# A change to a kernel

A Trainium2 kernel in raw Bass. Each change is traced through the code before it is run; then its result is given, and at the end why.

## The inputs

From the reference program:

~~~python
D_MODEL = 1024
BATCH = 1
SEQ = 512
DEPTH = 1
CHUNK = 64
D_MIX = D_MODEL
HEAD_DIM = 64
ATT_WIDTH = 3 * D_MIX // 8
ATT_HEADS = ATT_WIDTH // HEAD_DIM
ATT_PAST_CHUNKS = 8
ATT_BAND = (ATT_PAST_CHUNKS + 1) * CHUNK
REL_CLIP = 128
ML_WIDTH = 3 * D_MIX // 8
ML_HEADS = ML_WIDTH // HEAD_DIM
CONV_WIDTH = 4
GLA_WIDTH = D_MIX - ATT_WIDTH - ML_WIDTH
GLA_HEADS = 4
GLA_DV = GLA_WIDTH // GLA_HEADS
GLA_DK = GLA_DV // 2
GLA_KW = GLA_HEADS * GLA_DK
GLA_RANK = 16
GLA_TAU = 16.0
IN_SPLITS = (ATT_WIDTH, ATT_WIDTH, ATT_WIDTH, ATT_WIDTH,
             ML_WIDTH, ML_WIDTH, ML_WIDTH, ML_WIDTH, ML_HEADS, ML_HEADS, ML_WIDTH,
             GLA_KW, GLA_KW, GLA_WIDTH, GLA_RANK, GLA_WIDTH)
D_IN = sum(IN_SPLITS)
EPS = 1e-6
NEG = -1e30
DEPTH_2 = 2
MEM_LEN = 256
N_MIXERS = 3
N_MIX_HEADS = 12
MIX_WIDTH = N_MIX_HEADS * HEAD_DIM
N_MEM_HEADS = 4
MEM_WIDTH = N_MEM_HEADS * HEAD_DIM
OUT_WIDTH = MIX_WIDTH + MEM_WIDTH
Q_BLOCK = 128
MLA_Q_RANK = 256
MLA_KV_RANK = 128
def setup_inputs(seed=0):
    out = dict(first_inputs(seed))
    for name, value in second_inputs(seed + 1).items():
        if name != "x":
            out[name + "_2"] = value
    return out
def setup_inputs(seed=0):
    import zlib
    import numpy as np
    out = dict(_drawn_inputs(seed))
    spreads = {}
    factors = {'b_alpha': 3.353,
     'rel_bias': 8.0,
     'mem_norm_2': 8.0,
     'mem_q_gain_2': 8.0,
     'mem_k_gain_2': 8.0,
     'fox_q_gain_2': 3.997,
     'fox_k_gain_2': 4.813,
     'mla_qa_norm_2': 8.0,
     'mla_kva_norm_2': 5.508,
     'mla_q_gain_2': 8.0,
     'mla_k_gain_2': 8.0,
     'ffn_conv_b_2': 5.606}
    for name, (base, spread) in spreads.items():
        noise = np.random.default_rng([zlib.crc32(name.encode()), seed]).standard_normal(out[name].shape)
        drawn = base * np.exp(spread * noise) if base else spread * noise
        out[name] = jnp.asarray(drawn.astype(out[name].dtype))
    for name, factor in factors.items():
        out[name] = (out[name] * factor).astype(out[name].dtype)
    return out
~~~

## The kernel

This version passes the check below. Parts that the changes do not touch are left out, as marked.

~~~python
import itertools
from contextlib import ExitStack, contextmanager
import numpy as np
import concourse.bass as bass
from concourse import mybir
F32 = mybir.dt.float32
F32R = mybir.dt.float32r
BF16 = mybir.dt.bfloat16
I32 = mybir.dt.int32
ALU = mybir.AluOpType
ACT = mybir.ActivationFunctionType
AX = mybir.AxisListType.X
MUL, ADD, SUB, MAX, MIN = ALU.mult, ALU.add, ALU.subtract, ALU.max, ALU.min
P = 128
T = 512
D = 1024
# ... lines 17 to 29 left out
    def tm(key, name, l, c0, cols, step=384):
# ... lines 31 to 39 left out
    for part, (k0, kt) in enumerate(FV_K):
# ... lines 41 to 51 left out
        for part, (k0, kt) in enumerate(FV_K):
# ... lines 53 to 68 left out
OFFSET = {}
# ... lines 70 to 83 left out
        self.K, self.sem, self.n = K, sem, 0
    def up(self, *names, frees=(), by=1):
        self.n += by
        for name in names:
            assert self.K.counting or self.K.value[name] == (self, self.n), name
            self.K.value[name] = (self, self.n)
        for name in frees:
            self.K.freed.setdefault(name, {})[id(self)] = (self, self.n)
        return self.sem, by
    def last(self):
        return self, self.n
class Waits:
    def __init__(self, e, K):
        self.e, self.K, self.seen = e, K, {}
    def wait_ge(self, signal, value):
        if value > self.seen.get(id(signal), 0):
            self.seen[id(signal)] = value
            self.e.wait_ge(signal.sem, value)
class Ring:
    def __init__(self, K, buffers, place=None):
        self.K, self.buffers, self.place, self.n = K, buffers, {} if place is None else place, 0
        K.rings.append(self)
    def start(self):
        self.n = 0
        for b in self.buffers:
            b.holder = None
    def go_on_at(self, i):
        self.n = i
    def take(self, q, name):
        b = self.buffers[self.n % len(self.buffers)]
        self.n += 1
        self.place[name] = b
        return b.take(q, name)
    def __getitem__(self, name):
        return self.place.get(name, self.buffers[0]).t
class Buffer:
    def __init__(self, K, t, after=()):
        self.K, self.t, self.after, self.holder = K, t, after, None
    def take(self, q, name):
        if self.holder is not None:
            for signal, value in self.K.freed.get(self.holder, {}).values():
                q.wait_ge(signal, value)
            assert self.K.counting or self.holder in self.K.freed, (self.holder, name)
        else:
            for event in self.after:
                q.wait_ge(*self.K.at(event))
        self.holder = name
        return self.t
class Counted:
    def then_inc(self, sem, by):
        return self
class Counting:
    ins = Counted()
    def wait_ge(self, sem, value):
        pass
    def matmul(self, *a, **k):
        return self.ins
# ... lines 141 to 143 left out
class Kernel:
    def at(self, name):
        if self.counting:
            return self.value.get(name, (self.pe, 0))
        return self.value[name]
    def bank(self, name):
        return self.in_bank.get(name, self.RA.buffers[0]).t
    def col(self, name, i=0, n=P):
        a = VECS[name][0] + i
        return self.vc[0:n, a:a + 1]
# ... lines 154 to 161 left out
        kt, n = CHUNKS[key][3], CHUNKS[key][5]
        hi, lo = (w[i % 3][:, 0:kt * n].rearrange("p (k n) -> p k n", k=kt) for w in (self.whi, self.wlo))
# ... lines 164 to 173 left out
def sp_load(e, q, K):
    i = K.nload
    K.nload += 1
    key = K.order[i]
    w = CHUNKS[key][3] * CHUNKS[key][5]
    src = K.d["wts"][OFFSET[key]:OFFSET[key] + P * w].rearrange("(p w) -> p w", p=P)
    if i >= 3:
        q.wait_ge(*K.at(("wlo", i - 3)))
    e.dma_start(K.stage[i % 3][:, 0:w], src).then_inc(*K.wts_in[i % 3].up(("staged", i), by=16))
# ... lines 183 to 194 left out
    to = at + w // 4 if PIECES[g] else w
    return slice(at, to), to == w
def act_split(e, q, K, g):
    made = 0
    while due(K, K.nhi, g, made):
        i, made = K.nhi, made + 1
        p, last = piece(K, i, K.hi_at, g)
# ... lines 202 to 205 left out
        K.nhi, K.hi_at = (i + 1, 0) if last else (i, p.stop)
def dve_split(e, q, K, g):
    made = 0
    while due(K, K.nlo, g, made):
        i, made = K.nlo, made + 1
        p, last = piece(K, i, K.lo_at, g)
# ... lines 212 to 214 left out
        K.nlo, K.lo_at = (i + 1, 0) if last else (i, p.stop)
# ... lines 216 to 220 left out
    def __init__(self, gen, hi, lo, base=0):
        self.gen, self.hi, self.lo, self.base = gen, hi, lo, base
def pe_fm(e, q, K, key, x, kt, n, ring=None, rows=P, name=None, mid=None):
    i, hi, lo = K.chunk(q, *key)
# ... lines 225 to 232 left out
def pe_tm(e, q, K, key, g, x, tiles, cols, mid=None):
    outs = []
    i, hi, lo = K.chunk(q, key, g, 0)
# ... lines 236 to 246 left out
    i, hi, lo = K.chunk(q, key, g, 1)
# ... lines 248 to 255 left out
def pe_tiles(e, q, K, key, g, x, tiles, cols, extra=None, soon=False):
# ... lines 257 to 260 left out
        i, hi, lo = two[half]
# ... lines 262 to 279 left out
def pe_turn(e, q, K, name, src, tiles, ring=None):
# ... lines 281 to 284 left out
def act_hi(e, q, K, name, bank, hi, scale=None):
    n = hi.shape[-1]
    q.wait_ge(*K.at(bank))
    if scale is None:
        e.copy(hi, K.bank(bank)[:, 0:n]).then_inc(*K.act.up(name))
    else:
        e.activation(hi, K.bank(bank)[:, 0:n], ACT.Identity, scale=scale).then_inc(*K.act.up(name))
def dve_lo(e, q, K, name, bank, made, lo, hi, scale=None):
    n = hi.shape[-1]
    q.wait_ge(*K.at(made))
    if scale is None:
        e.tensor_tensor(lo, K.bank(bank)[:, 0:n], hi.bitcast(F32), SUB).then_inc(*K.dve.up(name, frees=[bank]))
    else:
        e.scalar_tensor_tensor(out=lo, in0=K.bank(bank)[:, 0:n], scalar=scale, in1=hi.bitcast(F32), op0=MUL,
                               op1=SUB).then_inc(*K.dve.up(name, frees=[bank]))
def act_rstd(e, q, K, name, o, i, n, frees=()):
    e.activation(o, i, ACT.Ln, scale=1.0 / n, bias=K.epsc[0:i.shape[0], 0:1]).then_inc(*K.act.up((name, "ln"), frees=frees))
    q.wait_ge(*K.at((name, "ln")))
    e.activation(o, o, ACT.Exp, scale=-0.5).then_inc(*K.act.up(name))
def act_token_squares(e, q, K, name, src, tiles, at, loaded):
    for c in range(tiles):
        for hf in range(2):
            t = K.tmp.take(q, (name, "junk", c, hf))
            q.wait_ge(*K.at((loaded, c)))
            e.activation(t[:], src[:, c, hf * 512:(hf + 1) * 512], ACT.Square,
                         accum_out=K.small[:, at + 2 * c + hf:at + 2 * c + hf + 1]).then_inc(
                *K.act.up((name, "sq", c, hf), frees=[(name, "junk", c, hf)]))
def dve_token_sums(e, q, K, name, tiles, at):
    q.wait_ge(*K.at((name, "sq", tiles - 1, 1)))
    s = K.small
    e.tensor_tensor(s[:, at + 16:at + 16 + tiles], s[:, at:at + 2 * tiles:2], s[:, at + 1:at + 2 * tiles:2],
                    ADD).then_inc(*K.dve.up((name, "sum")))
def act_evac(e, q, K, name, bank, o, i):
    q.wait_ge(*K.at(bank))
    e.copy(o, i).then_inc(*K.act.up(name, frees=[bank]))
def dve_evac(e, q, K, name, bank, o, i):
    q.wait_ge(*K.at(bank))
    e.tensor_copy(o, i).then_inc(*K.dve.up(name, frees=[bank]))
def pool_init(e, q, K):
    def mset(name, ap, v, after=None):
        if after:
            q.wait_ge(*K.at(after))
        q.wait_ge(*K.pool.last())
        e.memset(ap, v).then_inc(*K.pool.up(name))
# ... lines 329 to 333 left out
    mset("id0", K.ident[:], 0.0)
    sel("ident", K.ident[:], ALU.not_equal, 1.0, "id0")
    mset("epsc", K.epsc[:], EPS)
    mset("ones", K.ones[:], 1.0)
    mset("blk0", K.blk[:], 0.0)
    mset("blk1", K.blk[0:64, 0:64], 1.0, "blk0")
    mset("blk", K.blk[64:128, 64:128], 1.0)
# ... lines 341 to 347 stand in the diff
    yield
def act_init(e, q, K):
    e.preload_act_table_set(LOGEXP)
    yield
def dve_init(e, q, K):
    q.wait_ge(*K.at("ones"))
    q.wait_ge(*K.at("blk"))
    e.tensor_copy(K.blkr[:], K.blk[:]).then_inc(*K.dve.up("blkr"))
# ... lines 356 to 368 stand in the diff
        e.dma_start(K.U[:, hh, :], skew).then_inc(*K.bias_in.up(*["u_in"] * (hh == 5), by=16))
    e.dma_start(K.bg[0:64, :], K.d["b_gates"].rearrange("a n -> n a")).then_inc(*K.gates_in.up(by=16))
    e.dma_start(K.gml[:], K.d["ml_norm_g"][0:1, :].to_broadcast([P, 384])).then_inc(*K.gates_in.up(by=16))
    e.dma_start(K.wal[64:80, :], K.d["w_alpha"].rearrange("a r n -> (a r) n")).then_inc(*K.gates_in.up(by=16))
# ... lines 373 to 393 stand in the diff
        q.wait_ge(*K.at(("x_in", c)))
        if c:
# ... lines 396 to 429 stand in the diff
    yield from pe_tiles(e, q, K, "av", 0, x, 4, 384)
    for key in (("ak", 1), ("aq", 2), ("ak", 2)):
# ... lines 432 to 455 left out
    for c in range(4):
        q.wait_ge(*K.at(("gtok", c)))
# ... lines 458 to 475 left out
    yield from pe_tiles(e, q, K, "mo", 0, x, 4, 384, rows)
# ... lines 477 to 479 left out
    yield from pe_tiles(e, q, K, "mg", 0, x, 4, 384)
    fm(("gqk", 0))
    yield
    yield from pe_tiles(e, q, K, "gv", 0, x, 4, 256)
    fm(("gqk", 1))
    yield
    yield from pe_tiles(e, q, K, "ag", 0, x, 4, 384, soon=True)
    yield from pe_tiles(e, q, K, "gg", 0, x, 4, 256)
def gate_columns(K, c):
# ... lines 489 to 526 stand in the diff
    aqk(2)
    yield
    akk(2)
    yield
    for c in range(4):
        if c % 2 == 1:
            c -= 1
            b = ("mv", 0, "c", c)
            q.wait_ge(*K.at("gtok0"))
# ... lines 536 to 544 stand in the diff
    conv(3)
    conv_silu(0)
# ... lines 547 to 551 left out
    e.activation(K.gts[:], K.bank("gateT")[0:80, :], ACT.Identity, bias=K.bg[:, 0:1]).then_inc(
# ... lines 553 to 558 left out
    e.activation(K.em, K.em, ACT.Exp, scale=-1.0).then_inc(*K.act.up("em"))
    yield
# ... lines 561 to 567 stand in the diff
            conv_silu(4)
        if c == 2:
            t = K.tmp.take(q, "al")
            q.wait_ge(*K.at("alrow"))
            e.activation(t[:], K.bank("alrow")[:], ACT.Identity, bias=K.col("b_alpha")).then_inc(
# ... lines 573 to 577 left out
    conv(5)
    conv_silu(2)
# ... lines 580 to 635 stand in the diff
    aqk(2)
    yield
    akk(2)
    yield
    for c in range(4):
        if c % 2 == 1:
            b = ("mv", 0, "c", c)
            q.wait_ge(*K.at("gtok0"))
# ... lines 644 to 652 stand in the diff
    conv(3)
    conv_silu(0)
# ... lines 655 to 657 left out
    ones6 = K.ones[32:38, 0:1].to_broadcast([6, T])
    dve_log_sigmoid(e, q, K, "fr", K.fr, 6)
    e.tensor_tensor_scan(K.Fsum, ones6, K.fr, 0.0, MUL, ADD).then_inc(*K.dve.up("Fsum"))
    q.wait_ge(*K.at("Fsum"))
    q.wait_ge(*K.at("gts"))
    e.tensor_tensor(K.aj[0:6, :], K.gts[0:6, :], K.Fsum, SUB).then_inc(*K.dve.up("aj"))
    q.wait_ge(*K.at("aj"))
    e.tensor_tensor_scan(K.Am, K.ones[0:6, 0:1].to_broadcast([6, T]), K.aj[0:6, :], 0.0, MUL, MAX).then_inc(*K.dve.up("Am"))
    q.wait_ge(*K.at("Am"))
    e.tensor_tensor(K.em, K.Fsum, K.Am, ADD).then_inc(*K.dve.up("FA"))
# ... lines 668 to 674 left out
    e.tensor_tensor(K.amr[32:38, :], K.Am, K.amr[0:6, :].bitcast(F32), SUB).then_inc(*K.dve.up("amr"))
    q.wait_ge(*K.at("amr"))
    e.tensor_tensor(K.sela[:], K.ident[0:64, 0:6], K.ident[0:64, 32:38], ADD).then_inc(*K.dve.up("sela"))
    yield
    for c in range(4):
# ... lines 680 to 686 left out
        if c == 3:
# ... lines 688 to 691 left out
            e.tensor_tensor_scan(K.bT[:], K.ones[:, 0:1].to_broadcast([P, T]), al, 0.0, MUL, ADD).then_inc(
# ... lines 693 to 699 left out
    for c in range(4):
        t, b = K.tmp["mg", c][:, 0:384], ("mg", 0, "c", c)
        q.wait_ge(*K.at(("mo", "ln", c)))
# ... lines 703 to 732 stand in the diff
        for _ in range(n):
            yield
    q.wait_ge(*K.at("u_in"))
    q.wait_ge(*K.pool.last())
# ... lines 737 to 744 stand in the diff
    for c in range(4):
        q.wait_ge(*K.at("gains1"))
        q.wait_ge(*K.at(("G0", c)))
        q.wait_ge(*K.pool.last())
        e.tensor_tensor(K.G[:, c, :], K.G[:, c, :], K.gml[:], MUL).then_inc(*K.pool.up(("G", c)))
        yield
    yield from steps(6)
    for c in range(4):
        y = K.yt[:, c, 0:384]
        q.wait_ge(*K.at(("att", "fin", 2)))
        q.wait_ge(*K.at(("ag", "silu", c)))
# ... lines 756 to 758 left out
    for c in range(4):
        q.wait_ge(*K.at(("gg", "silu", c)))
        q.wait_ge(*K.pool.last())
        e.tensor_tensor(K.gg[:, c, :], K.gg[:, c, :], K.ggn[:], MUL).then_inc(*K.pool.up(("gg", c)))
        yield
def pool_masks(e, q, K):
    q.wait_ge(*K.at(("att", "fin", 2)))
# ... lines 766 to 786 left out
def sp_again(e, q, K):
# ... lines 788 to 790 left out
    e.dma_start(K.fgr[:], K.d["final_g"].rearrange("(a n) -> a n", a=1).to_broadcast([P, D])).then_inc(
# ... lines 792 to 794 left out
    for c in range(4):
        e.dma_start(K.xt[:, c, :], x[:, c, :]).then_inc(*K.again_in.up(*["x2_in"] * (c == 3), by=16))
    q.wait_ge(*K.at(("gl", "O", 3)))
    for c in range(2):
        e.dma_start(K.memt[:, c, :], mem[:, c, :]).then_inc(*K.mem_in[c].up(("mem_in", c), by=16))
# ... lines 800 to 805 left out
        self.tri, self.factor = tri, factor
class Attention:
    def __init__(self, name, heads, rings, P, pt, st, mx, rs, out, gen=None, y=None, given=None, pta=None, out_bank=lambda p: p % 2):
        self.name, self.heads, self.pt, self.st, self.mx, self.rs = name, heads, pt, st, mx, rs
        self.out, self.gen, self.y, self.P = out, gen, y, P
        self.S, self.T, self.O, self.R, self.S4 = rings
# ... lines 812 to 821 left out
        self.last = [max(t for t, item in enumerate(self.items) if item[0] // 2 == p) for p in range(len(heads) // 2)]
# ... lines 823 to 837 left out
        return self.last.index(t) if t in self.last else None
# ... lines 839 to 842 left out
def pe_att(e, q, K, A):
    N = len(A.items)
    def score(ts):
        at = [(t, A.items[t][1], A.heads[A.items[t][0]], A.n(t), (A.S4 if A.items[t][0] < 4 else A.S).take(q, (A.name, "S", t))) for t in ts]
# ... lines 847 to 883 left out
        at = ((h % 2) * 4 + i) * 64
# ... lines 885 to 891 left out
    for t in A.steps:
# ... lines 893 to 906 left out
        if A.prep(t):
            prep, which = A.prep(t)
            name, src, nz = prep(which)
# ... lines 910 to 918 left out
def act_att(e, q, K, A):
    N = len(A.items)
    def soft(t):
# ... lines 922 to 924 left out
        src = A.st[A.name, "s", t] if A.heads[h].bias else K.bank((A.name, "S", t))
        factor = 1.0
        if A.heads[h].factor:
            factor, made = A.heads[h].factor(i)
# ... lines 929 to 936 left out
    for t in A.steps:
# ... lines 938 to 943 left out
        if A.prep(t):
            prep, which = A.prep(t)
            name, scale, r = prep(which + "h")
# ... lines 947 to 956 left out
def dve_att(e, q, K, A):
# ... lines 958 to 987 left out
    for t in A.steps:
# ... lines 989 to 998 left out
        if A.prep(t - 1):
            prep, which = A.prep(t - 1)
            name, scale, r = prep(which + "h")
            hi, lo = K.mring[which][name]
            q.wait_ge(*K.at((name, "hi")))
            e.scalar_tensor_tensor(out=lo[:], in0=K.bank((name, "T"))[0:96, :], scalar=scale, in1=hi[:].bitcast(F32),
                                   op0=MUL, op1=SUB).then_inc(*K.dve.up((name, "lo"), frees=[(name, "T")]))
        for wait, tiles in ((6, (2, 3)), (5, (0, 1))):
# ... lines 1007 to 1025 left out
    e.activation(t, t, ACT.Exp, scale=-1.0).then_inc(*K.act.up((name, "exp")))
# ... lines 1027 to 1048 left out
        at = [(h, J, K.RS1.take(q, ("ml", "S", h, J))) for h, J in ml_pair(u)]
# ... lines 1050 to 1095 left out
def dve_ml(e, q, K):
    for u in range(ML_STEPS):
# ... lines 1098 to 1107 left out
        for h in range(6):
            if u == ml_out(h):
                ov = K.bank(("ml", "O", h))[:, 0:260].rearrange("p (i n) -> p i n", i=4)
                den = K.mden[:, h, :]
# ... lines 1112 to 1181 left out
        for b, sign in ((0, -1.0), (1, 1.0)):
# ... lines 1183 to 1199 left out
def pe_gla(e, q, K):
    def turn(at):
        for kt in TURNED.get(at, ()):
            q.wait_ge(*K.at(("ya", 3) if kt < 3 else ("ml", "y", 5)))
            pe_turn(e, q, K, ("yT", kt), lambda c: K.yt[:, c, kt * P:(kt + 1) * P], 4, K.RG)
    for at_i, li in enumerate(LEVELS):
# ... lines 1206 to 1211 left out
        if li != 1:
            banks = [K.RG.take(q, ("gl", "B", 1 if li == 0 else li, h)) for h in range(4)]
# ... lines 1214 to 1260 left out
    at = slice(32 * a, 32 * a + 32)
# ... lines 1262 to 1292 left out
def dve_masks(e, q, K):
    for li in (7, 2, 3, 4, 5, 6):
        if li < 7:
            q.wait_ge(*K.at(("msk", li)))
        src = K.msk[:, li - 2, :] if li < 7 else K.ident[:]
# ... lines 1298 to 1301 left out
    for kt in TURNED.get(at, ()):
        act_hi(e, q, K, ("y1", "hi", kt), ("yT", kt), K.yh[:, kt, :])
def turned_lo(e, q, K, at):
    for kt in TURNED.get(at, ()):
# ... lines 1306 to 1339 left out
    def last(i):
        q.wait_ge(*K.at(("gl", "r", i)))
        e.tensor_tensor(K.hg[:, i], K.hg[:, i], K.small[:, 64 + 4 * i:68 + 4 * i].unsqueeze(2).to_broadcast([P, 4, 64]),
                        MUL).then_inc(*K.dve.up(("gl", "n", i)))
        q.wait_ge(*K.at(("gl", "n", i)))
        q.wait_ge(*K.at(("gg", i)))
        e.tensor_tensor(K.yt[:, i, 768:1024], K.hg[:, i].rearrange("p h n -> p (h n)"), K.gg[:, i, :], MUL).then_inc(
            *K.dve.up(("gl", "y", i)))
# ... lines 1348 to 1363 left out
    for _ in LEVELS:
# ... lines 1365 to 1373 left out
        for kt in (6, 7):
# ... lines 1375 to 1390 left out
        for step, _ in enumerate(pe_tm(e, q, K, "wo1", gi, x, 4, n, turn_last if gi == 0 else None)):
# ... lines 1392 to 1405 left out
        for kt in range(4 * i, 4 * i + 4):
            turn(kt)
        yield
def act_wo1(e, q, K):
# ... lines 1410 to 1417 left out
    for kt in (6, 7):
        act_hi(e, q, K, ("y1", "hi", kt), ("yT", kt), K.yh[:, kt, :])
    yield
    for n, (gi, c) in enumerate(ITEMS):
# ... lines 1422 to 1428 left out
        if gi == 1:
            for kt in (2 * c, 2 * c + 1):
                q.wait_ge(*K.at(("memT", c)))
                e.activation(K.mh[:, kt, :], K.bank(("memT", c))[:, kt % 2 * 256:kt % 2 * 256 + 256], ACT.Identity,
                             scale=K.col("mem_norm", kt)).then_inc(*K.act.up(("m", "hi", kt)))
# ... lines 1434 to 1451 left out
        for kt in range(4 * i, 4 * i + 4):
# ... lines 1453 to 1461 left out
    for kt in (6, 7):
# ... lines 1463 to 1508 left out
        for kt in range(4 * i, 4 * i + 4):
# ... lines 1510 to 1525 left out
    hi, lo = parts[name, "parts"]
    q.wait_ge(*K.at((name, "hi")))
    q.wait_ge(*K.pool.last())
    e.tensor_tensor(lo[:], K.tmp[name][:], hi[:].bitcast(F32), SUB).then_inc(*K.pool.up((name, "lo"), frees=[name]))
def pe_sum_parts(e, q, K, parts, name, o, w, start, stop, made):
    hi, lo = parts[name, "parts"]
# ... lines 1532 to 1545 left out
    e.tensor_tensor(t[:], K.tmp["sq", s, 0][:] if k == 1 else t[:], K.tmp["sq", s, k][:], ADD).then_inc(
        *K.pool.up(("sq sum", s, k), frees=[("sq", s, n) for n in ((0, 1) if k == 1 else (k,))]))
# ... lines 1548 to 1561 left out
    name, at = GAINS[s]
    e.activation(K.xu[0][:, m, :], K.xT[:, m, :], ACT.Identity, scale=K.col(name, at + m)).then_inc(*K.act.up((("u", s), "hi", m)))
def dve_scaled(e, q, K, s, m):
    name, at = GAINS[s]
# ... lines 1566 to 1571 left out
    for n, key in enumerate(PAIRS[s]):
        i, hi, lo = K.chunk(q, *key)
# ... lines 1574 to 1583 left out
def act_norm(e, q, K, s, gen):
    rb = K.hold.take(q, ("rb", s))
# ... lines 1586 to 1604 left out
        e.scalar_tensor_tensor(out=t[:], in0=K.xT[:, k, :], scalar=K.col(gname, g0 + k), in1=K.hold["rb", s][:], op0=MUL,
                               op1=MUL).then_inc(*K.dve.up((gen, "n", k)))
# ... lines 1607 to 1609 left out
    for key in PAIRS[s]:
        q.wait_ge(*K.at(PAIRS[s][1]))
        e.tensor_tensor(divided(K, s, key), K.bank(key)[:], K.hold["rb", s][:], MUL).then_inc(
            *K.dve.up((key, "made"), frees=[key, ("rb", s)]))
# ... lines 1614 to 1622 left out
    at = FV[g][0] - 1536
    n = min(FV[g][1], 768 - at)
    return K.fv[:, c, at:at + n], n
def pe_fox(e, q, K):
    x = Parts("h2", K.hhi, K.hlo)
    def values(g, c, part, chunk):
        i, hi, lo = chunk
        k0, kt = FV_K[part]
# ... lines 1631 to 1637 left out
    def sums(j):
# ... lines 1639 to 1697 left out
        hi, lo, g = fox_out(K, j)
# ... lines 1699 to 1732 left out
        hi, lo, g = fox_out(K, j)
# ... lines 1734 to 1808 left out
        hi, lo, g = fox_out(K, j)
# ... lines 1810 to 1859 left out
        m, i, hi, lo, b = tile
# ... lines 1861 to 1906 left out
    up, down, (ahi, alo, cr) = f"up{l}", f"down{l}", K.ff[l]
# ... lines 1908 to 1935 left out
def act_ffn(e, q, K, l):
    up, down, (ahi, alo, cr) = f"up{l}", f"down{l}", K.ff[l]
# ... lines 1938 to 1943 left out
    def silu(ch):
# ... lines 1945 to 1987 left out
    up, down, (ahi, alo, cr) = f"up{l}", f"down{l}", K.ff[l]
# ... lines 1989 to 2029 left out
    up, down, (ahi, alo, cr) = f"up{l}", f"down{l}", K.ff[l]
# ... lines 2031 to 2126 left out
def pe_lat(e, q, K):
    x = Parts("h3", K.hhi, K.hlo)
    def sums(name, js, ring):
# ... lines 2130 to 2135 left out
        i, hi, lo = K.chunk(q, *key)
# ... lines 2137 to 2163 left out
def act_lat(e, q, K):
# ... lines 2165 to 2168 left out
    def norm(s, js):
        rb = K.hold.take(q, ("lrb", s))
# ... lines 2171 to 2246 left out
    hi, lo = K.lhi, K.llo
    for s in range(16):
        for c in tiles_at(j, "gq", s):
# ... lines 2250 to 2268 left out
    qt, kt = K.grp[j]
# ... lines 2270 to 2299 left out
def dve_group(e, q, K, j):
    qt, kt = K.grp[j]
    rq, rk = K.r16[:, 2 * j, :], K.r16[:, 2 * j + 1, :]
    def sums(name, r, c):
        q.wait_ge(*K.at((name, j, c, "sq")))
        e.tensor_reduce(r[:, 4 * c:4 * c + 4], K.tsq[name, j, c, "sq"][:, 0:384].rearrange("p (h n) -> p h n", h=4), AX,
                        ADD).then_inc(*K.dve.up((name, j, c, "sum"), frees=[(name, j, c, "sq")]))
# ... lines 2307 to 2321 left out
def pool_group(e, q, K, j):
    qt, kt = K.grp[j]
    cb = K.cosT[:].unsqueeze(2).to_broadcast([P, 4, 4, 16])
    sb = K.sinT[:].unsqueeze(2).to_broadcast([P, 4, 4, 16])
# ... lines 2326 to 2354 left out
    for _ in range(4):
        yield
    for h in range(4):
# ... lines 2358 to 2360 left out
        e.tensor_tensor(x, x, rk[:, h:16:4].unsqueeze(2).to_broadcast([P, 4, 96]), MUL).then_inc(
            *K.pool.up(("k", j, "normed", h)))
    yield
    for _ in range(3):
        yield
def mla_heads(K):
    def head(h):
# ... lines 2368 to 2378 left out
        return Head(lambda i: part("q", 0)[:, i * P:(i + 1) * P], lambda n: part("k", 0)[:, 0:n],
# ... lines 2380 to 2382 left out
                    factor=lambda i: (K.r16[:, 2 * j, 4 * i + h % 4:4 * i + h % 4 + 1], ("q", j, "r")))
    return [head(h) for h in range(12)]
def weave(*parts):
    at = [((i + 0.5) / n, k, name) for k, (name, n) in enumerate(parts) for i in range(n)]
# ... lines 2387 to 2434 left out
def run(e, q, K, signal, stages, ahead=None, behind=None):
    begun = {}
    for g, name in enumerate(SCHEDULE):
        K.step = g
# ... lines 2439 to 2454 left out
        assert next(stage, "end") == "end", name
def pe_program(e, K):
# ... lines 2457 to 2463 stand in the diff
        "group1": lambda: pe_group(e, q, K, 1, K.RH), "group2": lambda: pe_group(e, q, K, 2, K.RQ),
        "norm1": lambda: pe_norm(e, q, K, 1), "norm2": lambda: pe_norm(e, q, K, 2),
        "norm3": lambda: pe_norm(e, q, K, 3), "out0": lambda: pe_out(e, q, K, 0), "out1": lambda: pe_out(e, q, K, 1),
        "ffn0": lambda: pe_ffn(e, q, K, 0), "ffn1": lambda: pe_ffn(e, q, K, 1)})
def act_program(e, K):
    q = Waits(e, K)
    K.nhi = K.hi_at = 0
    run(e, q, K, K.act, {
        "init": lambda: act_init(e, q, K), "x": lambda: act_x(e, q, K), "den": lambda: act_den(e, q, K),
# ... lines 2473 to 2504 left out
def sp_program(e, K):
# ... lines 2506 to 2511 left out
    for m in (6, 7):
        q.wait_ge(*K.at(("stored", m)))
def memory(nc, K, ctx):
    def sb(name, shape, dt=F32, scope=ctx):
        return scope.enter_context(nc.sbuf_tensor(name, shape, dt))
# ... lines 2517 to 2527 left out
    banks = [Buffer(K, ctx.enter_context(nc.psum_tensor(f"bank{i}", [P, 512], F32))) for i in range(8)]
# ... lines 2529 to 2543 left out
    ctx.enter_context(nc.sbuf_tensor("phase", [P, 96], F32, align_bytes=512))
# ... lines 2545 to 2554 left out
    K.xT = sb("xT", [P, 8, T])
    K.tmp = ring("tmp", 5, [P, T])
    K.tmpd = Ring(K, [Buffer(K, b.t) for b in K.tmp.buffers[3:5]])
    with ExitStack() as s:
        K.amr = sb("amr", [64, T], F32R, s)
# ... lines 2560 to 2565 stand in the diff
        K.Am, K.fr = K.aj[32:38, :], K.gts[32:38, :]
        K.gml, K.ggn, K.wal = sb("gml", [P, 384], scope=s), sb("ggn", [P, 256], scope=s), sb("wal", [80, P], scope=s)
        K.sela = sb("sela", [64, 6], F32R, s)
        K.bg, K.acol, K.ecol = sb("bg", [80, 1], scope=s), sb("acol", [P, 4, 6], scope=s), sb("ecol", [P, 4, 6], scope=s)
# ... lines 2570 to 2576 stand in the diff
    with above(10240) as s:
        K.mh, K.ml = sb("mh", [P, 8, 256], F32R, s), sb("ml", [P, 8, 256], F32R, s)
        K.memt = sb("memt", [P, 2, D], scope=s)
    with above(10240) as s:
        K.ATT, K.gg = sb("ATT", [P, 4, 4, P], scope=s), sb("gg", [P, 4, 256], scope=s)
        K.AXT = [sb(f"AX{J}", [P, 4, (3 - J) * P], scope=s) for J in range(3)]
    with above(35328) as s:
        K.aqh, K.aql, K.akh, K.akl = (sb(n, [P, 3, T], F32R, s) for n in ("aqh", "aql", "akh", "akl"))
        K.av, K.U = sb("av", [P, 4, 384], scope=s), sb("U", [P, 6, 512], scope=s)
# ... lines 2586 to 2669 left out
def build(nc, d, out):
# ... lines 2671 to 2673 left out
    with ExitStack() as ctx:
        def signal(name):
            return Signal(K, ctx.enter_context(nc.semaphore(name)))
        K.pe, K.act, K.dve, K.pool = (signal(n) for n in ("product", "scalar_made", "vector_made", "pool_made"))
# ... lines 2678 to 2686 stand in the diff
                s.n = 0
            for r in K.rings:
# ... lines 2689 to 2694 left out
        with nc.Block() as block:
            @block.tensor
            def _(e):
                pe_program(e, K)
            @block.scalar
            def _(e):
                act_program(e, K)
            @block.vector
            def _(e):
                dve_program(e, K)
            @block.gpsimd
            def _(e):
                pool_program(e, K)
            @block.sync
            def _(e):
                sp_program(e, K)
def lay_out(inputs):
# ... lines 2712 to 2727 left out
    put("qa", a["mla_qa_norm_2"][0].reshape(2, P).T)
    put("kva", a["mla_kva_norm_2"].reshape(1, P).T)
    put("b_alpha", a["b_alpha"].reshape(1, P).T)
# ... lines 2731 to 2734 left out
    for l in range(2):
        put(f"cw{l}", a["ffn_conv_w_2"][l].reshape(3, 44, P).transpose(2, 1, 0).reshape(P, 132))
# ... lines 2737 to 2742 stand in the diff
        out[k] = a[k]
    return {k: np.ascontiguousarray(v) for k, v in out.items()}
# ... lines 2745 to 2755 left out
~~~

## The check

Each version is built for the chip and then run in the instruction-level simulator with its race detector on. The run must end, and the outputs must be finite and agree with the reference within bounds. A version can fail by a data race, a semaphore race, a deadlock, NaN or inf, wrong values, a read of memory that it has not written, or a refusal by the build. The simulator fills memory that was never written with NaN and refuses most reads of bytes that still belong to an earlier tile.

## Change 1, to the kernel above

~~~diff
--- before.py
+++ after.py
@@ -341,7 +341,6 @@
     mset("idb0", K.identb[:], 0.0)
     sel("identb", K.identb[:], ALU.not_equal, 1.0, "idb0")
     mset("zerob", K.zerob[:], 0.0)
-    mset("gtok0", K.gtok[:], 0.0)
     mset("bg0", K.bg[64:80, :], 0.0)
     mset("mk0", K.maskb[:], 0.0)
     sel("maskb", K.maskb[:], ALU.is_ge, NEG, "mk0")
@@ -356,13 +355,17 @@
     yield
 def sp_init(e, q, K):
     x = K.d["x"].rearrange("a (c p) n -> p (a c) n", p=P)
+    sp_load(e, q, K)
+    for j in range(4):
+        e.dma_start(K.xin[:, 2 * j:2 * j + 2, :], K.d["x_turned"][j]).then_inc(*K.turned_in[j].up(("xin", j), by=16))
+        if j == 0:
+            e.dma_start(K.vc[:], K.d["vecs"]).then_inc(*K.consts_in.up(by=16))
+            e.dma_start(K.fb[:], K.d["fox_b_f_2"].rearrange("a n -> n a")).then_inc(*K.consts_in.up("consts", by=16))
+        if j == 1:
+            sp_load(e, q, K)
+    sp_load(e, q, K)
     for c in range(4):
         e.dma_start(K.yt[:, c, :], x[:, c, :]).then_inc(*K.x_in[c].up(("x_in", c), by=16))
-        if c == 1:
-            e.dma_start(K.vc[:], K.d["vecs"]).then_inc(*K.consts_in.up(by=16))
-            e.dma_start(K.fb[:], K.d["fox_b_f_2"].rearrange("a n -> n a")).then_inc(*K.consts_in.up("consts", by=16))
-    for _ in range(3):
-        sp_load(e, q, K)
     for hh in range(6):
         src = K.d["rel_ext"][hh:hh + 1, 1:513]
         skew = bass.AP(tensor=src.tensor, offset=src.offset, ap=[[1, P], [1, 512]])
@@ -373,21 +376,30 @@
     e.dma_start(K.ggn[:], K.d["gla_norm_g"][0:1, :].to_broadcast([P, 256])).then_inc(*K.gates_in.up("gains1", by=16))
     yield
 def act_x(e, q, K):
+    yield
+    q.wait_ge(*K.at("consts"))
+    for kt in range(8):
+        q.wait_ge(*K.at(("xin", kt // 2)))
+        e.activation(K.hhi[:, kt, :], K.xin[:, kt, :], ACT.Identity, scale=K.col("norm_g", kt)).then_inc(
+            *K.act.up(("h1", "hi", kt)))
+    yield
+def dve_x(e, q, K):
+    yield
+    for kt in range(8):
+        q.wait_ge(*K.at(("h1", "hi", kt)))
+        e.scalar_tensor_tensor(out=K.hlo[:, kt, :], in0=K.xin[:, kt, :], scalar=K.col("norm_g", kt), in1=K.hhi[:, kt, :].bitcast(F32),
+                               op0=MUL, op1=SUB).then_inc(*K.dve.up(("h1", "lo", kt)))
+    yield
+def act_factors(e, q, K):
     q.wait_ge(*K.at("epsc"))
     for c in range(4):
         t = K.tmp.take(q, ("x", "junk", c))
         q.wait_ge(*K.at(("x_in", c)))
         e.activation(t[:], K.yt[:, c, 0:512], ACT.Square, accum_out=K.small[:, 2 * c:2 * c + 1]).then_inc(
             *K.act.up(("x", "sq", c), frees=[("x", "junk", c)]))
-        r = K.small[:, 16 + c:17 + c]
-        q.wait_ge(*K.at(("x", "sum", c)))
-        act_rstd(e, q, K, ("x_r", c), r, r, D)
-    yield
-    q.wait_ge(*K.at("consts"))
-    for kt in range(8):
-        act_hi(e, q, K, ("h1", "hi", kt), ("xT", kt), K.hhi[:, kt, :], K.col("norm_g", kt))
-    yield
-def dve_x(e, q, K):
+    q.wait_ge(*K.at(("x", "sums")))
+    act_rstd(e, q, K, "x_r", K.small[:, 16:20], K.small[:, 16:20], D)
+def dve_factors(e, q, K):
     s = K.small
     for c in range(4):
         xc = K.yt[:, c, 512:1024]
@@ -396,34 +408,36 @@
             q.wait_ge(*K.at(("x", "sq2", c - 1)))
         e.tensor_tensor_reduce(K.hold.buffers[0].t[:], xc, xc, 1.0, 0.0, MUL, ADD, s[:, 2 * c + 1:2 * c + 2]).then_inc(
             *K.dve.up(("x", "sq2", c)))
-        q.wait_ge(*K.at(("x", "sq2", c)))
-        q.wait_ge(*K.at(("x", "sq", c)))
-        e.tensor_tensor(s[:, 16 + c:17 + c], s[:, 2 * c:2 * c + 1], s[:, 2 * c + 1:2 * c + 2], ADD).then_inc(
-            *K.dve.up(("x", "sum", c)))
-        q.wait_ge(*K.at(("x_r", c)))
-        e.tensor_scalar(K.yt[:, c, :], K.yt[:, c, :], s[:, 16 + c:17 + c], None, MUL).then_inc(*K.dve.up(("yt", c)))
-    yield
-    for kt in range(8):
-        dve_lo(e, q, K, ("h1", "lo", kt), ("xT", kt), ("h1", "hi", kt), K.hlo[:, kt, :], K.hhi[:, kt, :],
-               K.col("norm_g", kt))
-    yield
-def pe_x(e, q, K):
+    q.wait_ge(*K.at(("x", "sq2", 3)))
+    q.wait_ge(*K.at(("x", "sq", 3)))
+    e.tensor_tensor(s[:, 16:20], s[:, 0:8:2], s[:, 1:8:2], ADD).then_inc(*K.dve.up(("x", "sums")))
+    q.wait_ge(*K.at("x_r"))
+    e.tensor_scalar(s[:, 20:24], s[:, 16:20], -1.0, None, MUL).then_inc(*K.dve.up("x_nr"))
+def pe_factors(e, q, K):
+    b = K.RG.take(q, "rb")
     q.wait_ge(*K.at("ident"))
-    yield
-    banks = [(K.RA if kt < 7 else K.STAT).take(q, ("xT", kt)) for kt in range(8)]
+    q.wait_ge(*K.at("x_r"))
     for c in range(4):
-        q.wait_ge(*K.at(("yt", c)))
-        for kt in range(8):
-            z = e.transpose(banks[kt][:, c * P:(c + 1) * P], K.yt[:, c, kt * P:(kt + 1) * P], K.ident[:])
-            if c == 3:
-                z.then_inc(*K.pe.up(("xT", kt)))
-    yield
+        z = e.matmul(b[:, c * P:(c + 1) * P], factor(K, c).to_broadcast([P, P]), K.ident[:], start=True, stop=True)
+    z.then_inc(*K.pe.up("rb"))
+def factor(K, c, sign=1):
+    return K.small[:, 16 + c:17 + c] if sign > 0 else K.small[:, 20 + c:21 + c]
+def act_factor_evac(e, q, K, name, bank, o, i, c):
+    q.wait_ge(*K.at("x_nr"))
+    q.wait_ge(*K.at(bank))
+    e.activation(o, i, ACT.Identity, scale=factor(K, c)).then_inc(*K.act.up(name, frees=[bank]))
+def dve_factor_evac(e, q, K, name, bank, o, i, c):
+    q.wait_ge(*K.at("x_nr"))
+    q.wait_ge(*K.at(bank))
+    e.tensor_scalar(o, i, factor(K, c), None, MUL).then_inc(*K.dve.up(name, frees=[bank]))
 def pe_den(e, q, K):
     x = Parts("h1", K.hhi, K.hlo)
     def fm(key):
         pe_fm(e, q, K, key, x, 8, T, K.RP)
     for key in (("aq", 0), ("ak", 0)):
         pe_fm(e, q, K, key, x, 8, T, K.RG)
+        if key[0] == "ak":
+            pe_factors(e, q, K)
         yield
     fm(("aq", 1))
     yield
@@ -489,38 +503,42 @@
     b, o = K.bank(("mv", 0, "c", c)), K.gtok[:, c, :]
     return [(o[:, 0:64].rearrange("p (g n) -> p g n", g=2)[:, :, 0:6], b[:, 384:396].rearrange("p (g n) -> p g n", g=2)),
             (o[:, 64:80], b[:, 396:412])]
-def act_sigmoid_ln(e, q, K, name, t, src, made):
+def act_sigmoid_ln(e, q, K, name, t, src, made, scale=-1.0):
     q.wait_ge(*K.at(made))
-    e.activation(t, src, ACT.Exp, scale=-1.0).then_inc(*K.act.up((name, "exp")))
+    e.activation(t, src, ACT.Exp, scale=scale).then_inc(*K.act.up((name, "exp")))
     q.wait_ge(*K.at((name, "exp")))
     e.activation(t, t, ACT.Ln, bias=1.0).then_inc(*K.act.up((name, "ln")))
-def act_sigmoid(e, q, K, name, t, src, made):
-    act_sigmoid_ln(e, q, K, name, t, src, made)
+def act_sigmoid(e, q, K, name, t, src, made, scale=-1.0):
+    act_sigmoid_ln(e, q, K, name, t, src, made, scale)
     q.wait_ge(*K.at((name, "ln")))
     e.activation(t, t, ACT.Exp, scale=-1.0).then_inc(*K.act.up((name, "sig")))
 def act_den(e, q, K):
     def aqk(i):
-        act_hi(e, q, K, ("aqh", i), ("aq", i), K.aqh[:, i, :], 0.125)
+        q.wait_ge(*K.at(("n", "aq", i)))
+        e.copy(K.aqh[:, i, :], K.nt["n", "aq", i][:]).then_inc(*K.act.up(("aqh", i)))
     def akk(i):
-        act_hi(e, q, K, ("akh", i), ("ak", i), K.akh[:, i, :])
+        q.wait_ge(*K.at(("n", "ak", i)))
+        e.copy(K.akh[:, i, :], K.nt["n", "ak", i][:]).then_inc(*K.act.up(("akh", i)))
     def conv(m):
         t = K.tmp.take(q, ("cv", m))
-        q.wait_ge(*K.at(("mqk", m)))
-        e.activation(t[:], K.bank(("mqk", m))[:], ACT.Identity, scale=K.col("conv_w", 4 * m + 3)).then_inc(
+        q.wait_ge(*K.at(("n", "mqk", m)))
+        e.activation(t[:], K.nt["n", "mqk", m][:], ACT.Identity, scale=K.col("conv_w", 4 * m + 3)).then_inc(
             *K.act.up(("cv", m, 0)))
     def conv_silu(m):
         t = K.tmp.take(q, ("ce", m))
         act_sigmoid(e, q, K, ("ce", m), t[:], K.tmp["cv", m][:], ("cv", m, 3))
     yield
+    act_factors(e, q, K)
+    yield
+    act_evac(e, q, K, "rfac", "rb", K.rb, K.bank("rb")[:])
     aqk(0)
     yield
     akk(0)
-    yield
     aqk(1)
     yield
     for c in range(4):
         if c % 2 == 0:
-            act_evac(e, q, K, ("av", c), ("av", 0, "c", c), K.av[:, c, :], K.bank(("av", 0, "c", c))[:, 0:384])
+            act_factor_evac(e, q, K, ("av", c), ("av", 0, "c", c), K.av[:, c, :], K.bank(("av", 0, "c", c))[:, 0:384], c)
         yield
     akk(1)
     yield
@@ -536,9 +554,9 @@
             q.wait_ge(*K.at("mva1"))
             q.wait_ge(*K.at(b))
             for n, (o, i) in enumerate(gate_columns(K, c)):
-                e.copy(o, i).then_inc(*K.act.up(("gtok", c) if n else ("gtok", c, 0)))
-            act_evac(e, q, K, ("mva", c), b, K.mva[:, c, :, 0:64],
-                     K.bank(b)[:, 0:384].rearrange("p (h n) -> p h n", h=6))
+                e.activation(o, i, ACT.Identity, scale=factor(K, c)).then_inc(*K.act.up(("gtok", c) if n else ("gtok", c, 0)))
+            act_factor_evac(e, q, K, ("mva", c), b, K.mva[:, c, :, 0:64],
+                            K.bank(b)[:, 0:384].rearrange("p (h n) -> p h n", h=6), c)
         yield
     conv(0)
     yield
@@ -561,7 +579,8 @@
     for c in range(4):
         b = ("mo", 0, "c", c)
         q.wait_ge(*K.at(b))
-        e.activation(K.G[:, c, :], K.bank(b)[:, 0:384], ACT.Exp, scale=-1.0).then_inc(*K.act.up(("mo", "exp", c), frees=[b]))
+        e.activation(K.G[:, c, :], K.bank(b)[:, 0:384], ACT.Exp, scale=factor(K, c, -1)).then_inc(
+            *K.act.up(("mo", "exp", c), frees=[b]))
         q.wait_ge(*K.at(("mo", "exp", c)))
         e.activation(K.G[:, c, :], K.G[:, c, :], ACT.Ln, bias=1.0).then_inc(*K.act.up(("mo", "ln", c)))
         if c == 0:
@@ -580,56 +599,70 @@
     yield
     for c in range(4):
         t = K.tmp.take(q, ("mg", c))
-        act_sigmoid_ln(e, q, K, ("mg", c), t[:, 0:384], K.bank(("mg", 0, "c", c))[:, 0:384], ("mg", 0, "c", c))
+        act_sigmoid_ln(e, q, K, ("mg", c), t[:, 0:384], K.bank(("mg", 0, "c", c))[:, 0:384], ("mg", 0, "c", c),
+                       factor(K, c, -1))
         q.wait_ge(*K.at(("mg", "both", c)))
         e.activation(t[:, 0:384], t[:, 0:384], ACT.Exp, scale=-1.0).then_inc(*K.act.up(("mg", "sig", c)))
         if c == 0:
             conv_silu(5)
         yield
-    q.wait_ge(*K.at(("att", "fin", 2)))
-    q.wait_ge(*K.at(("gqk", 0)))
-    e.activation(K.gq[:], K.bank(("gqk", 0))[:], ACT.Identity, scale=32 ** -0.5).then_inc(*K.act.up("gq", frees=[("gqk", 0)]))
     yield
     for c in range(4):
         if c % 2 == 0:
-            act_evac(e, q, K, ("gv", c), ("gv", 0, "c", c), K.gv[:, c, :], K.bank(("gv", 0, "c", c))[:, 0:256])
+            act_factor_evac(e, q, K, ("gv", c), ("gv", 0, "c", c), K.gv[:, c, :], K.bank(("gv", 0, "c", c))[:, 0:256], c)
         yield
     act_level(e, q, K, 8)
     yield
     for c in range(4):
         t = K.tmp.take(q, ("agt", c))
-        act_sigmoid(e, q, K, ("ag", c), t[:, 0:384], K.bank(("ag", 0, "c", c))[:, 0:384], ("ag", 0, "c", c))
+        act_sigmoid(e, q, K, ("ag", c), t[:, 0:384], K.bank(("ag", 0, "c", c))[:, 0:384], ("ag", 0, "c", c),
+                    factor(K, c, -1))
         yield
     for c in range(4):
         t = K.tmp.take(q, ("ggt", c))
-        act_sigmoid(e, q, K, ("gg", c), t[:, 0:256], K.bank(("gg", 0, "c", c))[:, 0:256], ("gg", 0, "c", c))
+        act_sigmoid(e, q, K, ("gg", c), t[:, 0:256], K.bank(("gg", 0, "c", c))[:, 0:256], ("gg", 0, "c", c),
+                    factor(K, c, -1))
         yield
 def dve_den(e, q, K):
+    def normed(key, i, scale):
+        t = K.nt.take(q, ("n", key, i))
+        q.wait_ge(*K.at("rfac"))
+        q.wait_ge(*K.at((key, i)))
+        e.scalar_tensor_tensor(out=t[:], in0=K.bank((key, i))[:], scalar=scale, in1=K.rb, op0=MUL, op1=MUL).then_inc(
+            *K.dve.up(("n", key, i), frees=[(key, i)]))
+        return t
     def aqk(i):
-        dve_lo(e, q, K, ("aql", i), ("aq", i), ("aqh", i), K.aql[:, i, :], K.aqh[:, i, :], 0.125)
+        t = normed("aq", i, 0.125)
+        q.wait_ge(*K.at(("aqh", i)))
+        e.tensor_tensor(K.aql[:, i, :], t[:], K.aqh[:, i, :].bitcast(F32), SUB).then_inc(
+            *K.dve.up(("aql", i), frees=[("n", "aq", i)]))
     def akk(i):
-        dve_lo(e, q, K, ("akl", i), ("ak", i), ("akh", i), K.akl[:, i, :], K.akh[:, i, :])
+        t = normed("ak", i, 1.0)
+        q.wait_ge(*K.at(("akh", i)))
+        e.tensor_tensor(K.akl[:, i, :], t[:], K.akh[:, i, :].bitcast(F32), SUB).then_inc(
+            *K.dve.up(("akl", i), frees=[("n", "ak", i)]))
     def conv(m):
-        b = K.bank(("mqk", m))
+        b = normed("mqk", m, 1.0)
         t = K.tmp["cv", m]
         for s in range(1, 4):
             q.wait_ge(*K.at(("cv", m, s - 1)))
             e.scalar_tensor_tensor(out=t[:, s:T], in0=b[:, 0:T - s], scalar=K.col("conv_w", 4 * m + 3 - s), in1=t[:, s:T],
-                                   op0=MUL, op1=ADD).then_inc(*K.dve.up(("cv", m, s), frees=[("mqk", m)] * (s == 3)))
+                                   op0=MUL, op1=ADD).then_inc(*K.dve.up(("cv", m, s), frees=[("n", "mqk", m)] * (s == 3)))
     def conv_silu(m):
         q.wait_ge(*K.at((("ce", m), "sig")))
         e.tensor_tensor(K.cqk[:, m, :], K.tmp["cv", m][:], K.tmp["ce", m][:], MUL).then_inc(
             *K.dve.up(("cqk", m), frees=[("cv", m), ("ce", m)]))
     yield
+    dve_factors(e, q, K)
+    yield
     aqk(0)
     yield
     akk(0)
-    yield
     aqk(1)
     yield
     for c in range(4):
         if c % 2 == 1:
-            dve_evac(e, q, K, ("av", c), ("av", 0, "c", c), K.av[:, c, :], K.bank(("av", 0, "c", c))[:, 0:384])
+            dve_factor_evac(e, q, K, ("av", c), ("av", 0, "c", c), K.av[:, c, :], K.bank(("av", 0, "c", c))[:, 0:384], c)
         yield
     akk(1)
     yield
@@ -644,9 +677,9 @@
             q.wait_ge(*K.at("mva1"))
             q.wait_ge(*K.at(b))
             for n, (o, i) in enumerate(gate_columns(K, c)):
-                e.tensor_copy(o, i).then_inc(*K.dve.up(("gtok", c) if n else ("gtok", c, 0)))
-            dve_evac(e, q, K, ("mva", c), b, K.mva[:, c, :, 0:64],
-                     K.bank(b)[:, 0:384].rearrange("p (h n) -> p h n", h=6))
+                e.tensor_scalar(o, i, factor(K, c), None, MUL).then_inc(*K.dve.up(("gtok", c) if n else ("gtok", c, 0)))
+            dve_factor_evac(e, q, K, ("mva", c), b, K.mva[:, c, :, 0:64],
+                            K.bank(b)[:, 0:384].rearrange("p (h n) -> p h n", h=6), c)
         yield
     conv(0)
     yield
@@ -703,30 +736,37 @@
         q.wait_ge(*K.at((("mg", c), "ln")))
         e.tensor_tensor(t, t, K.G[:, c, :], ADD).then_inc(*K.dve.up(("mg", "both", c)))
         q.wait_ge(*K.at(("mg", "sig", c)))
-        e.tensor_tensor(K.G[:, c, :], K.bank(b)[:, 0:384], t, MUL).then_inc(*K.dve.up(("G0", c), frees=[b, ("mg", c)]))
+        e.scalar_tensor_tensor(out=K.G[:, c, :], in0=K.bank(b)[:, 0:384], scalar=factor(K, c), in1=t, op0=MUL, op1=MUL).then_inc(
+            *K.dve.up(("G0", c), frees=[b, ("mg", c)]))
         if c == 0:
             conv_silu(5)
         yield
+    q.wait_ge(*K.at(("att", "fin", 2)))
+    q.wait_ge(*K.at(("gqk", 0)))
+    e.scalar_tensor_tensor(out=K.gq[:], in0=K.bank(("gqk", 0))[:], scalar=32 ** -0.5, in1=K.rb, op0=MUL, op1=MUL).then_inc(
+        *K.dve.up("gq", frees=[("gqk", 0)]))
     yield
     for c in range(4):
         if c % 2 == 1:
-            dve_evac(e, q, K, ("gv", c), ("gv", 0, "c", c), K.gv[:, c, :], K.bank(("gv", 0, "c", c))[:, 0:256])
+            dve_factor_evac(e, q, K, ("gv", c), ("gv", 0, "c", c), K.gv[:, c, :], K.bank(("gv", 0, "c", c))[:, 0:256], c)
         yield
     q.wait_ge(*K.at(("att", "fin", 2)))
-    dve_evac(e, q, K, "gk", ("gqk", 1), K.gk[:], K.bank(("gqk", 1))[:])
+    q.wait_ge(*K.at(("gqk", 1)))
+    e.tensor_tensor(K.gk[:], K.bank(("gqk", 1))[:], K.rb, MUL).then_inc(*K.dve.up("gk", frees=[("gqk", 1)]))
     dve_level(e, q, K, 8)
     yield
     for c in range(4):
         t, b = K.tmp["agt", c][:, 0:384], ("ag", 0, "c", c)
         q.wait_ge(*K.at((("ag", c), "sig")))
-        e.tensor_tensor(t, K.bank(b)[:, 0:384], t, MUL).then_inc(*K.dve.up(("ag", "silu", c), frees=[b]))
+        e.scalar_tensor_tensor(out=t, in0=K.bank(b)[:, 0:384], scalar=factor(K, c), in1=t, op0=MUL, op1=MUL).then_inc(
+            *K.dve.up(("ag", "silu", c), frees=[b]))
         yield
     for c in range(4):
         b = ("gg", 0, "c", c)
         q.wait_ge(*K.at(("ml", "y", 5)))
         q.wait_ge(*K.at((("gg", c), "sig")))
-        e.tensor_tensor(K.gg[:, c, :], K.bank(b)[:, 0:256], K.tmp["ggt", c][:, 0:256], MUL).then_inc(
-            *K.dve.up(("gg", "silu", c), frees=[b, ("ggt", c)]))
+        e.scalar_tensor_tensor(out=K.gg[:, c, :], in0=K.bank(b)[:, 0:256], scalar=factor(K, c), in1=K.tmp["ggt", c][:, 0:256],
+                               op0=MUL, op1=MUL).then_inc(*K.dve.up(("gg", "silu", c), frees=[b, ("ggt", c)]))
         yield
 def pool_den(e, q, K):
     def steps(n):
@@ -737,8 +777,11 @@
     e.memset(K.U[0:64, :, 0:64], NEG).then_inc(*K.pool.up("U"))
     q.wait_ge(*K.pool.last())
     e.memset(K.mva[:, :, :, 64:65], 1.0).then_inc(*K.pool.up("mva1"))
-    for c in range(4):
-        q.wait_ge(*K.at(("yt", c)))
+    q.wait_ge(*K.at(("h1", "hi", 7)))
+    q.wait_ge(*K.at(("h1", "lo", 7)))
+    q.wait_ge(*K.pool.last())
+    e.memset(K.gtok[:], 0.0).then_inc(*K.pool.up("gtok0"))
+    q.wait_ge(*K.at(("x", "sq2", 3)))
     q.wait_ge(*K.pool.last())
     e.memset(K.amr[:].bitcast(F32), 0.0).then_inc(*K.pool.up("amr0"))
     yield from steps(25)
@@ -2457,7 +2500,7 @@
     q = Waits(e, K)
     K.nchunk = 0
     run(e, q, K, K.pe, {
-        "x": lambda: pe_x(e, q, K), "den": lambda: pe_den(e, q, K), "att": lambda: pe_att(e, q, K, K.att),
+        "den": lambda: pe_den(e, q, K), "att": lambda: pe_att(e, q, K, K.att),
         "ml": lambda: pe_ml(e, q, K), "gla": lambda: pe_gla(e, q, K), "wo1": lambda: pe_wo1(e, q, K), "fox": lambda: pe_fox(e, q, K),
         "foxatt": lambda: pe_att(e, q, K, K.foxatt), "lat": lambda: pe_lat(e, q, K),
         "mlaatt": lambda: pe_att(e, q, K, K.mlaatt), "group0": lambda: pe_group(e, q, K, 0, K.RH),
@@ -2560,6 +2603,8 @@
     K.hold = ring("hold", 1, [P, T])
     K.kmn, K.kmg, K.vmem = sb("kmn", [P, 2, 256]), sb("kmg", [P, 2, 256]), sb("vmem", [P, 2, 256])
     K.yt = K.xT[:].rearrange("p a b -> p (a b)").rearrange("p (c n) -> p c n", c=4)
+    K.rb = K.kmn[:].rearrange("p a b -> p (a b)")
+    K.nt = Ring(K, [Buffer(K, K.vmem[:].rearrange("p a b -> p (a b)"))])
     K.Fsum = K.em = K.kmg[0:6].rearrange("p a b -> p (a b)")
     with above(0) as s:
         K.bT, K.gts, K.aj = sb("bT", [P, T], scope=s), sb("gts", [80, T], scope=s), sb("aj", [38, T], scope=s)
@@ -2570,7 +2615,10 @@
         K.mden, K.nref = sb("mden", [P, 6, 4], scope=s), sb("nref", [P, 3], scope=s)
         mx, rs = sb("att_mx", [P, 6, 4], scope=s), sb("att_rs", [P, 6, 4], scope=s)
     with above(10240) as s:
-        K.mva, K.cqk = sb("mva", [P, 4, 6, 65], scope=s), sb("cqk", [P, 6, T], scope=s)
+        K.mva = sb("mva", [P, 4, 6, 65], scope=s)
+        with ExitStack() as s2:
+            K.xin = sb("xin", [P, 8, T], scope=s2)
+        K.cqk = sb("cqk", [P, 6, T], scope=s)
         with ExitStack() as s2:
             K.gtok = sb("gtok", [P, 4, 80], scope=s2)
         K.G = sb("G", [P, 4, 384], scope=s)
@@ -2678,9 +2726,10 @@
         K.wts_in = [signal(f"staged{i}") for i in range(3)]
         K.consts_in, K.bias_in, K.gates_in = signal("consts_in"), signal("bias_in"), signal("gates_in")
         K.again_in, K.late_in = signal("again_in"), signal("late_in")
+        K.turned_in = [signal(f"turned_in{j}") for j in range(4)]
         K.x_in, K.mem_in = [signal(f"x_in{c}") for c in range(4)], [signal(f"mem_in{c}") for c in range(2)]
         K.stored = [signal("stored0"), signal("stored1")]
-        signals = [K.pe, K.act, K.dve, K.pool, K.consts_in, K.bias_in, K.gates_in, K.again_in, K.late_in, *K.wts_in, *K.x_in, *K.mem_in, *K.stored]
+        signals = [K.pe, K.act, K.dve, K.pool, K.consts_in, K.bias_in, K.gates_in, K.again_in, K.late_in, *K.wts_in, *K.x_in, *K.turned_in, *K.mem_in, *K.stored]
         memory(nc, K, ctx)
         def start():
             for s in signals:
@@ -2737,6 +2786,7 @@
         put(f"cb{l}", a["ffn_conv_b_2"][l].reshape(44, P).T)
     rel = a["rel_bias"][0]
     out = {"pos": a["positions_2"].reshape(4, P).T, "wts": np.concatenate(parts), "vecs": vec,
+           "x_turned": a["x"][0].T.reshape(4, 2, P, T).transpose(0, 2, 1, 3),
            "rel_ext": np.concatenate([rel, np.repeat(rel[:, 256:257], 640 - 257, axis=1)], axis=1)}
     for k in ("x", "mem_2", "fox_b_f_2", "b_gates", "ml_norm_g", "gla_norm_g", "w_alpha", "final_g",
               "mla_q_gain_2", "mla_k_gain_2"):
~~~

### Trace

**Step 1. The hunks.**
- pool_init: the `gtok0` memset goes.
- sp_init: four DMAs `x_turned` → `K.xin` on four new semaphores; weight loads and constants reordered.
- act_x/dve_x: hi and lo parts come from `xin`, unscaled by the row norm. pe_x is gone.
- act/dve/pe_factors: sums, `x_r` in `small[:,16:20]`, `x_nr` in 20:24, bank "rb" from RG.
- act_den/dve_den: each projection is multiplied by the factor, through `K.rb` (in `kmn`), the ring `K.nt` (one buffer, in `vmem`), or `factor(K, c)`. `gq` moves from ACT to DVE.
- pool_den: `gtok0` moves here; `amr0` waits on `("x","sq2",3)`.
- memory: `xin` inside a closed scope after `mva`. build: semaphores. lay_out: `x_turned`.

**Step 2. Layout of the turned input.** `a["x"][0].T` is [1024,512]; reshaped to (4,2,128,512) and transposed to (4,128,2,512), so entry j,p,b,t is feature 256j+128b+p. `xin[:, 2j:2j+2, :]` receives [128,2,512], so `xin[p,kt,t]` is feature 128kt+p, as norm_g's column kt expects. ACT waits `("xin", kt // 2)`: kt=0 on j=0, kt=3 on j=1, kt=7 on j=3. Each has its own semaphore at 16, so no increments mix. `consts` is the second increment, at 32, and completes only when both DMAs have landed.

**Step 3. What do xin's bytes share?** From `above(10240)`: mva is 4·6·65·4 = 6240 bytes, to 16480; xin is 16384, to 32864. The regions at 35328 (aqh, U) lie above it. On its bytes lie, among others, cqk (12288 bytes, to 28768), then gtok (1280) and, in part, G (6144, to 34912). Could the old gtok memset have collided with the DMA? It has left pool_init. The new one follows waits on `("h1","hi",7)` and `("h1","lo",7)`, so both readers of xin have completed. The gtok writers still wait on `gtok0`. cqk is written by DVE after waits on ACT results derived from PE products of h1, hence after every xin read; G is written by ACT from bank "mo", which needs the same parts. The above(0) tensors sum to under 10 KB, clear of this.

**Step 4. Hold and amr.** DVE's junk goes to `K.hold.buffers[0]`, allocated once amr's scope has closed, so it may share amr's bytes. The junk writes moved later, into den. `amr0` now waits on `("x","sq2",3)`, the last junk write, and the writes are chained by `("x","sq2",c-1)`. Covered.

**Step 5. Factor arithmetic.** Column 2c is ACT's accumulation, 2c+1 DVE's. DVE waits `sq2,3` and `sq,3`; both queues complete in order. `s[:,0:8:2]` and `s[:,1:8:2]` are four columns each. ACT waits `sums`, runs Ln in place, waits, then Exp(-0.5). PE waits `x_r`. The stationary operand is r_k broadcast over m, the moving one identity, so out[m,n] = r_n. Four column blocks fill 512 columns, each with start=True; none accumulates, so the clearing of bits in the bank, as the Trainium skill's PSUM page describes, harms nothing. The `z.then_inc` sits on the last matmul, and matmuls complete in order.

**Step 6. Can taking bank "rb" lock?** RG holds aq0 and ak0, whose banks are freed by `normed`, which waits on `rfac`, which needs rb. With only two RG buffers this would be a cycle. But pe_gla takes four RG names in one list, `for h in range(4)`, before producing into any of them; that needs four buffers. rb is the third take. No cycle here. RG's later rotation moves by one; holders are tracked per buffer, and the ring lists are left out.

**Step 7. Stage alignment.** act_x and dve_x keep two yields. In act_den the opening had four yields: start, after aqk0, akk0, aqk1; it now has start, after factors, aqk0, akk0+aqk1, again four. dve_den matches. PE step 1 (ak0, factors) needs nothing later than ACT and DVE step 1, which wait on x_in. PE's "x" is no longer in its dictionary; run's lookup is left out, but PE's printed keys already lack "init".

**Step 8. The nt ring.** One buffer. First trip: DVE takes for aq0, writes, ACT copies to aqh0, DVE waits `aqh`, subtracts, and frees. The next take, ak0, waits on that free event. For mqk, ACT reads it for cv 0; DVE shift 1 waits on it, and shift 3 frees. Last trip, conv(5): the same. Does the new ACT wait on DVE make a cycle? Everything ahead of `normed` in DVE's conv(m) waits only on ACT work that is ahead of ACT's conv(m), since act_den and dve_den go through the same steps in the same order. The tmp take is also ahead. No cycle.

**Step 9. Is every projection scaled exactly once?** aq, ak, mqk: `normed`, before the conv's token shift. av, mva, gate columns, gv: factor evacuations. mo and mg: exponent scale −r, with G0 multiplied by +r. ag, gg: −r in the sigmoid and +r on the product. gq, gk: rb. The rebinding `c -= 1` in act_den precedes `factor(K, c)`. gateT and alrow derive from scaled gtok. All are covered once.

**Step 10. Operands and waits.** STT takes one PSUM tensor, a [P,1] pointer or an immediate, and one SBUF tensor; legal, and every SBUF tensor starts at partition 0. ACT's uses of `factor(K,c,-1)` carry no wait, but ACT has passed `x_nr` at av tile 0. DVE's rb reads follow `rfac`. kmn and vmem are used by the memory part; its writers are not printed, though memt is loaded only after ("gl","O",3). Do other den-time users touch small 16:24? The printed GLA ones are at 64 and up; the `at` of the token squares is left out.

**Step 11. gq on DVE.** It waits on `("att","fin",2)`, in the last mg trip's following step. If DVE itself made that event later in its own order, this would hang; SCHEDULE and dve_att's end are left out. gk on DVE carries the same wait a few steps later, and pool's ya too. No printed line shows the cycle. Consumers wait on the name "gq", which DVE now raises.

**Step 12. Weighing.** No fault is established. The riskiest new access is the xin/gtok overlap, closed by the two `q.wait_ge(*K.at(("h1", ..., 7)))` lines before the memset. The remaining doubt is gq's place on DVE and late users of `small`. The forecast is a pass.

Verdict before the run: it passes the check (chance of passing: 80 in 100).

### Result

The version passed the check. It also gave the right result on a Trainium2 chip.

## Why change 1 passed

A near version failed with a semaphore race:

~~~text
SemaphoreRace: Activation (I-8935) waits for semaphore $113 x_in1 >= 16, which can be met by SP (I-14483) (incremented it to 16) and also by SP (I-14489) (incremented it to 32): on hardware the wait may pass after either.
~~~

From that version to this one (the hunks that bear on the fault; 3 others are left out):

~~~diff
--- before.py
+++ after.py
@@ -358,5 +358,5 @@
     sp_load(e, q, K)
     for j in range(4):
-        e.dma_start(K.xin[:, 2 * j:2 * j + 2, :], K.d["x_turned"][j]).then_inc(*K.x_in[j].up(("xin", j), by=16))
+        e.dma_start(K.xin[:, 2 * j:2 * j + 2, :], K.d["x_turned"][j]).then_inc(*K.turned_in[j].up(("xin", j), by=16))
         if j == 0:
             e.dma_start(K.vc[:], K.d["vecs"]).then_inc(*K.consts_in.up(by=16))
@@ -2726,7 +2727,8 @@
         K.consts_in, K.bias_in, K.gates_in = signal("consts_in"), signal("bias_in"), signal("gates_in")
         K.again_in, K.late_in = signal("again_in"), signal("late_in")
+        K.turned_in = [signal(f"turned_in{j}") for j in range(4)]
         K.x_in, K.mem_in = [signal(f"x_in{c}") for c in range(4)], [signal(f"mem_in{c}") for c in range(2)]
         K.stored = [signal("stored0"), signal("stored1")]
-        signals = [K.pe, K.act, K.dve, K.pool, K.consts_in, K.bias_in, K.gates_in, K.again_in, K.late_in, *K.wts_in, *K.x_in, *K.mem_in, *K.stored]
+        signals = [K.pe, K.act, K.dve, K.pool, K.consts_in, K.bias_in, K.gates_in, K.again_in, K.late_in, *K.wts_in, *K.x_in, *K.turned_in, *K.mem_in, *K.stored]
         memory(nc, K, ctx)
         def start():
~~~

The easiest place to break was the new input load. SP issues four `x_turned` DMAs and, with no wait on them, four `x` DMAs, so both groups can be in flight together. ACT waits on each `("xin", kt // 2)` and later on each `("x_in", c)`.

Here each `x_turned` DMA counts on its own semaphore, `K.turned_in[j].up(("xin", j), by=16)`, created by `K.turned_in = [signal(f"turned_in{j}") for j in range(4)]`. One DMA of 16 is the only increment that can reach 16 there, and likewise on each `x_in`.

The near version put `("xin", j)` on `K.x_in[j]`. Then `x_in1` took 16 for `xin` and 16 more for `yt`, to 32. The message says ACT's wait for `x_in1 >= 16` can be met by either SP increment. The deciding rule is the message's, and the Trainium skill's DMA page gives the reason: DMAs run on engines that finish independently, so two in flight on one semaphore can fill each other's count and the wait can pass with data still stale.

`consts_in` also takes two DMAs, but its wait is for the sum, 32, which needs both. The near version also differs in three hunks that are left out; the failure reported for it is the semaphore race, so its run tells nothing of those differences.

The trace in hindsight. Step 2 decided it: four `xin` loads, each with its own semaphore at 16. That is exactly what the near version lacked, though step 12 ranked the `xin`/`gtok` overlap as riskier. Step 10 is false in one detail: it gives every `scalar_tensor_tensor` one PSUM tensor, but the one in `dve_x` reads `K.xin` and `K.hhi` and those in `conv` read the `K.nt` buffer and `t`, two SBUF tensors each. All of these start at partition 0, so its conclusion that the operands are legal stands. Step 6 inferred the size of `RG` from `pe_gla`, and steps 7, 10 and 11 met left-out lines: the stage lookup, the `at` of the token squares, and the end of `dve_att`. The pass settles for this version that moving `gq` to DVE does not deadlock and that no late user of `small` spoils the factors within the check. The separate run on the chip gave the right result too.

To carry over. When a change adds DMAs beside others that the same queue issues without a wait between, check that no wait for a partial count sits on a semaphore both groups increment; a wait for the full sum is sound.
